# A change to a kernel

A Trainium2 kernel in raw Bass. Each change is traced through the code before it is run; then its result is given, and at the end why.

## The inputs

From the reference program:

~~~python
D_MODEL = 1024
BATCH = 1
SEQ = 256
DEPTH = 2
GRID_W = 64
NA_HEADS = 8
NA_HEAD_DIM = 64
NA_WIDTH = NA_HEADS * NA_HEAD_DIM
NA_KH_MAX = 8
NA_KW = 16
FN_GROUPS = 8
FN_GROUP_DIM = 64
FN_WIDTH = FN_GROUPS * FN_GROUP_DIM
LRU_BLOCKS = 8
LRU_BLOCK_DIM = 64
LRU_WIDTH = LRU_BLOCKS * LRU_BLOCK_DIM
LRU_C = 8.0
CONV_W = 4
CONV_PAD_LEFT = 2
N_BRANCH = 3
BRANCH_WIDTH = 512
SPLITS = [NA_WIDTH, 2 * NA_WIDTH, 3 * NA_WIDTH, 3 * NA_WIDTH + FN_WIDTH,
          3 * NA_WIDTH + FN_WIDTH + LRU_WIDTH, 3 * NA_WIDTH + FN_WIDTH + 2 * LRU_WIDTH]
IN_COLS = 3 * NA_WIDTH + FN_WIDTH + 2 * LRU_WIDTH + N_BRANCH * D_MODEL
D_FF = 3 * D_MODEL
N_EXPERTS = 8
TOP_K = 2
D_FF_EXPERT = D_FF // TOP_K
N_DENSE = (DEPTH + 1) // 2
N_MOE = DEPTH // 2
RMS_EPS = 1e-6
kernel_name = 'hybrid_na_fnet_rglru_moe_encoder'
_drawn_inputs = setup_inputs
def setup_inputs(seed: int = 0) -> dict:
    key = jax.random.key(seed)
    ks = jax.random.split(key, 24)
    f32 = jnp.float32
    def nrm(kk, shape, scale):
        return jax.random.normal(kk, shape, f32) * scale
    a_c = jax.random.uniform(ks[11], (DEPTH, 2, LRU_WIDTH), f32, 0.9, 0.999)
    a_base = a_c ** (1.0 / LRU_C)
    lru_lambda = jnp.log(a_base) - jnp.log1p(-a_base)
    return {
        'x': nrm(ks[0], (BATCH, SEQ, D_MODEL), 1.0),
        'norm_mix_g': 1.0 + nrm(ks[1], (DEPTH, D_MODEL), 0.02),
        'w_in': nrm(ks[2], (DEPTH, D_MODEL, IN_COLS), D_MODEL ** -0.5),
        'b_in': nrm(ks[3], (DEPTH, IN_COLS), 0.02),
        'na_rpb': nrm(ks[4], (DEPTH, NA_HEADS, 2 * NA_KH_MAX - 1, 2 * NA_KW - 1), 0.02),
        'conv_w': nrm(ks[5], (DEPTH, CONV_W, LRU_WIDTH), CONV_W ** -0.5),
        'conv_b': nrm(ks[6], (DEPTH, LRU_WIDTH), 0.02),
        'lru_wa': nrm(ks[7], (DEPTH, 2, LRU_BLOCKS, LRU_BLOCK_DIM, LRU_BLOCK_DIM), LRU_BLOCK_DIM ** -0.5),
        'lru_ba': nrm(ks[8], (DEPTH, 2, LRU_WIDTH), 0.02),
        'lru_wx': nrm(ks[9], (DEPTH, 2, LRU_BLOCKS, LRU_BLOCK_DIM, LRU_BLOCK_DIM), LRU_BLOCK_DIM ** -0.5),
        'lru_bx': nrm(ks[10], (DEPTH, 2, LRU_WIDTH), 0.02),
        'lru_lambda': lru_lambda,
        'w_branch': nrm(ks[12], (DEPTH, N_BRANCH, BRANCH_WIDTH, D_MODEL), BRANCH_WIDTH ** -0.5),
        'w_out': nrm(ks[13], (DEPTH, D_MODEL, D_MODEL), D_MODEL ** -0.5),
        'norm_ffn_g': 1.0 + nrm(ks[14], (DEPTH, D_MODEL), 0.02),
        'ffn_w_gu': nrm(ks[15], (N_DENSE, D_MODEL, 2 * D_FF), D_MODEL ** -0.5),
        'ffn_w_down': nrm(ks[16], (N_DENSE, D_FF, D_MODEL), D_FF ** -0.5),
        'router_w': nrm(ks[17], (N_MOE, D_MODEL, N_EXPERTS), D_MODEL ** -0.5),
        'moe_w_gu': nrm(ks[18], (N_MOE, N_EXPERTS, D_MODEL, 2 * D_FF_EXPERT), D_MODEL ** -0.5),
        'moe_w_down': nrm(ks[19], (N_MOE, N_EXPERTS, D_FF_EXPERT, D_MODEL), D_FF_EXPERT ** -0.5),
        'final_g': 1.0 + nrm(ks[20], (D_MODEL,), 0.02),
    }
def setup_inputs(seed=0):
    import zlib
    import numpy as np
    out = dict(_drawn_inputs(seed))
    spreads = {}
    factors = {'na_rpb': 14.599, 'lru_ba': 26.001, 'lru_bx': 7.631, 'final_g': 8.692}
    for name, (base, spread) in spreads.items():
        noise = np.random.default_rng([zlib.crc32(name.encode()), seed]).standard_normal(out[name].shape)
        drawn = base * np.exp(spread * noise) if base else spread * noise
        out[name] = __import__('jax').numpy.asarray(drawn.astype(out[name].dtype))
    for name, factor in factors.items():
        out[name] = (out[name] * factor).astype(out[name].dtype)
    return out
~~~

## The kernel

This version passes the check below. Parts that the changes do not touch are left out, as marked.

~~~python
import math
from contextlib import ExitStack
import numpy as np
import concourse.bass as bass
from concourse import mybir
F32 = mybir.dt.float32
F32R = mybir.dt.float32r
U32 = mybir.dt.uint32
I32 = mybir.dt.int32
ALU = mybir.AluOpType
ACT = mybir.ActivationFunctionType
AX_X = mybir.AxisListType.X
GELU_C = math.sqrt(2 / math.pi)
P = 128
SEQ, D = 256, 1024
TT = SEQ // P
KC = D // P
GRID_W = 64
ROWS = SEQ // GRID_W
HEADS, HD = 8, 64
KH_MAX, KW = 8, 16
BR = 512
BC = BR // P
IN_COLS = 3 * BR + BR + 2 * BR + 3 * D
D_FF = 3 * D
E, FE = 8, D_FF // 2
# ... lines 27 to 32 left out
RAW_MOE = 18
RH = 4
CUT, CUT_MOE = 512, 704
AHEAD = RH - 1
# ... lines 37 to 46 left out
FE_STEPS = FE // 512
U_EX = 12 * FE_STEPS
BASE_MIX = [0, U_MIX + U_FF]
BASE_FF = U_MIX
BASE_MOE = 2 * U_MIX + U_FF
AT_F1, AT_F2, AT_LF, AT_LB, AT_GELU, AT_ATT = 8, 12, 16, 25, 34, 28
AT_CONV = 9
AT_MASK = (14, 16, 18, 20)
UNITS_ATT = [(hp, t) for hp in range(HEADS // 2) for t in range(TT)]
# ... lines 56 to 59 left out
def constants():
# ... lines 61 to 71 left out
    col = i % GRID_W
    start = np.clip(col - KW // 2, 0, GRID_W - KW)
# ... lines 74 to 84 left out
def build(nc, x, norm_mix_g, w_in, b_in, rpb, conv_w, conv_b, lru_wa, lru_ba, lru_wx, lru_bx,
          lru_lambda, w_branch, w_out, norm_ffn_g, ffn_w_gu, ffn_w_down, router_w, moe_w_gu,
          moe_w_down, final_g, consts, out):
    with ExitStack() as ctx:
# ... lines 89 to 104 left out
        rows_in = gflat[:, 5 * D:5 * D + 2 * P].rearrange("p (a b) -> p a b", a=2)
# ... lines 106 to 110 left out
        N_BIAS, N_UX = HEADS * BT_SLOTS * GRID_W, BC * (SEQ + 4)
# ... lines 112 to 122 left out
        col = sb("col", [P, 192])
# ... lines 124 to 131 left out
        eps_t = sb("eps_t", [P, 1])
        ps = ctx.enter_context(nc.psum_tensor("ps", [P, 8, 512], F32))
        ux_in = ux_t[:, :, 2:2 + SEQ]
        cflat = conv_t[:, :, :].rearrange("p c s -> p (c s)")
        ident = cst[:, C_ID:C_ID + P]
        tri = cst[:, C_TRI:C_TRI + P]
        ones = cst[:, C_ONE:C_ONE + P]
        NB = IN_COLS // P
        O_CW = 2 * NB
# ... lines 141 to 143 left out
        O_LAM = O_BX + 4 * BC
        N_COL = O_LAM + 4 * BC
# ... lines 146 to 148 left out
        table_in = small[:, 6:7]
# ... lines 150 to 176 left out
        vec_t, col_ok, lam_act, col2_ok, zeroed = sem("vec_t"), sem("col_ok"), sem("lam_act"), sem("col2_ok"), sem("zeroed")
# ... lines 178 to 207 left out
        def place(u):
            if u < BASE_MOE:
                return raw[:, u % RAW, :], raw_full[u % RAW], 16 * (u // RAW + 1)
            turn, j = (u - BASE_MOE) // RAW_MOE, (u - BASE_MOE) % RAW_MOE
            if j < RAW:
                return raw[:, (BASE_MOE + j) % RAW, :], raw_full[(BASE_MOE + j) % RAW], 16 * ((BASE_MOE + j) // RAW + turn + 1)
            return mix[:, UNIT * (j - RAW):UNIT * (j - RAW + 1)], mix_full[j - RAW], 16 * (turn + 1)
        block = ctx.enter_context(nc.Block())
        @block.sync
        def _(sp):
            def load(base, k, src, i=0, per=0):
                u = base + k
                ring = RAW_MOE if u >= BASE_MOE else RAW
                dst, arrived, _ = place(u)
                if u >= ring:
                    sp.wait_ge(lo_dve, i * per + (u - ring + 1))
                    sp.wait_ge(lo_pool, i * per + (u - ring + 1))
                sp.dma_start(dst.rearrange("p (k n) -> p k n", k=src.shape[1]), src).then_inc(arrived, 16)
            def square(w, r, c):
                return w[256 * r:256 * r + 256, 512 * c:512 * c + 512].rearrange("(k p) n -> p k n", p=P)
# ... lines 228 to 240 stand in the diff
                                      [[1, GRID_W], [P, BT_SLOTS], [1, GRID_W]])
                        sp.dma_start(bias_t[r * GRID_W:(r + 1) * GRID_W, hd * BT_SLOTS:(hd + 1) * BT_SLOTS, :],
                                     src).then_inc(bias_in, 16)
            def load_vectors():
                sp.dma_start(rows_in[0:2 * NB, 0, :], b_in.rearrange("l (j p) -> (l j) p", p=P)).then_inc(vec_in, 16)
                r = 0
                for src, n in ((conv_w.rearrange("l t (m p) -> (l t m) p", p=P), O_CB - O_CW),
                               (conv_b.rearrange("l (m p) -> (l m) p", p=P), 2 * BC),
                               (lru_ba.rearrange("l d (m p) -> (l d m) p", p=P), 4 * BC),
                               (lru_bx.rearrange("l d (m p) -> (l d m) p", p=P), 4 * BC),
                               (lru_lambda.rearrange("l d (m p) -> (l d m) p", p=P), 4 * BC)):
                    sp.dma_start(rows_in[r:r + n, 1, :], src).then_inc(vec_in, 16)
                    r += n
                sp.dma_start(cst[:, P:], consts[:, P:]).then_inc(const_in, 16)
                sp.dma_start(rw[:, :, :], router_w[0].rearrange("(c p) e -> p c e", p=P)).then_inc(rw_in, 16)
            def mixer(l):
                if l:
                    sp.wait_ge(s_max, NA * l)
                    sp.wait_ge(lru_ps, 2 * l)
                k = 0
# ... lines 261 to 267 stand in the diff
                for dg, b in BRANCHES:
                    for r in range(2):
                        load(BASE_MIX[l], k, square(w_branch[l, b], r, dg))
                        k += 1
                for r in range(U_OUT):
                    load(BASE_MIX[l], k, wide(w_out[l], r))
                    k += 1
            def dense():
                gu, down = ffn_w_gu[0], ffn_w_down[0]
                for r in range(4):
                    load(BASE_FF, r, square(gu, r, 0))
                for r in range(4):
                    load(BASE_FF, 4 + r, square(gu, r, FF_STEPS))
                with sp.Fori(0, FF_STEPS - 1) as i:
                    for half in range(2):
                        for r in range(4):
# ... lines 284 to 286 left out
                    for r in range(4):
                        src = down[bass.ds(i * 512 + r * P, P), :].rearrange("(k p) n -> p k n", p=P)
                        load(BASE_FF + 8, 8 + r, src, i, 12)
                for r in range(4):
                    load(BASE_FF, U_FF - 4 + r, wide(down, 4 * (FF_STEPS - 1) + r))
            def experts(p):
                base = BASE_MOE + p * E * U_EX
# ... lines 294 to 296 left out
                with sp.Fori(0, E) as e:
                    k = 0
                    gu, dn = moe_w_gu[0, e], moe_w_down[0, e]
                    for what, s in (("gu", 0), ("gu", 1), ("dn", 0), ("gu", 2), ("dn", 1), ("dn", 2)):
                        if what == "gu":
                            for c in (s, FE_STEPS + s):
                                for r in range(4):
                                    load(base, k, square(gu, r, c), e, U_EX)
                                    k += 1
                        else:
                            for r in range(4):
                                load(base, k, wide(dn, 4 * s + r), e, U_EX)
# ... lines 309 to 325 left out
        def _(pool):
            def lo(base, k, i=0, per=0):
                u = base + k
                cut = CUT_MOE if base >= BASE_MOE else CUT
                pool.wait_ge(hi_done, i * per + (u + 1))
                pool.tensor_tensor(w_lo[:, u % RH, cut:], place(u)[0][:, cut:],
                                   w_hi[:, u % RH, cut:].bitcast(F32), ALU.subtract).then_inc(lo_pool, 1)
# ... lines 333 to 336 left out
            def mask_tables(l, hp):
                pool.wait_ge(const_in, 16)
                pool.wait_ge(bias_in, 16 * 2 * (HEADS * l + 2 * hp + 2))
# ... lines 340 to 343 left out
            def mixer(l):
                for k in range(U_MIX):
# ... lines 346 to 351 left out
                    lo(BASE_MIX[l], k)
            def dense():
                for k in range(8):
                    lo(BASE_FF, k)
                load_row(norm_mix_g, D, normed, 2 * TT * 2)
                with pool.Fori(0, FF_STEPS - 1) as i:
                    for k in range(12):
                        lo(BASE_FF + 8, k, i, 12)
                for k in range(4):
                    lo(BASE_FF + U_FF - 4, k)
            def experts(p):
                with pool.Fori(0, E) as e:
                    for k in range(U_EX):
                        lo(BASE_MOE + p * E * U_EX, k, e, U_EX)
# ... lines 366 to 380 left out
        def _(act):
            links = [0]
            def link(ins):
                links[0] += 1
                ins.then_inc(act_link, 1)
                act.wait_ge(act_link, links[0])
            def hi(base, k, i=0, per=0):
                u = base + k
                ring = RAW_MOE if u >= BASE_MOE else RAW
                src, arrived, count = place(u)
                act.wait_ge(arrived, 16 * (per // ring) * i + count)
                if u >= RH:
                    act.wait_ge(unit_used, i * per + (u - RH + 1))
                act.activation(w_hi[:, u % RH, :], src, ACT.Copy).then_inc(hi_done, 1)
            def norm(n):
                if n == 0:
                    act.wait_ge(eps_ok, 1)
                link(act.activation(table_in, eps_t[:, 0:1], ACT.Sqrt))
                for t in range(TT):
                    if n == 0:
                        act.wait_ge(x_in[t], 16)
                    else:
                        act.wait_ge(h_ready, TT * (n - 1) + t + 1)
                    act.activation(junk[:, t, :], h[:, t, :], ACT.Square, accum_out=ss[:, t:t + 1]).then_inc(squares, 1)
                    act.wait_ge(squares, TT * n + t + 1)
                    act.activation(rms[:, t:t + 1], ss[:, t:t + 1], ACT.Sqrt, scale=1.0 / D,
                                   bias=eps_t[:, 0:1]).then_inc(rms_ok, 1)
            def norm_hi(n):
                for b in range(4):
                    act.wait_ge(xt_ps, 4 * n + b + 1)
                    act.activation(xhf[:, 512 * b:512 * b + 512], ps[:, 4 + b, :], ACT.Copy).then_inc(xh_ok, 1)
            def mixer(l):
                B = BASE_MIX[l]
                if l == 0:
                    norm(0)
                for k in range(AHEAD):
                    hi(B, k)
                if l:
                    norm(2 * l)
                norm_hi(2 * l)
# ... lines 421 to 427 stand in the diff
                    if l == 0 and k == 8:
                        act.wait_ge(col2_ok, 1)
                        act.wait_ge(zeroed, 1)
                    n = k // 4 - 1
                    if k <= U_IN and k % 4 == 0 and n >= 0 and ACT_EVACS[n]:
                        g = GROUPS[n]
                        act.wait_ge(unit_used, group_end(l, n))
                        b0 = 2 * (n % 2)
                        bc = l * NB + 4 * g
                        if g == Q:
                            for m in range(2):
                                i = act.activation(q_t[:, m, :], ps[:, b0, SEQ * m:SEQ * m + SEQ], ACT.Identity,
                                                   scale=SCALE, bias=col2[:, O_BQ + 4 * l + m:O_BQ + 4 * l + m + 1])
                        elif g in (K, UX, UG):
                            for m in range(2):
                                dst = {K: k_t[:, m, :], UX: ux_t[:, m, 2:2 + SEQ],
                                       UG: ug_t[:, SEQ * m:SEQ * m + SEQ]}[g]
                                i = act.activation(dst, ps[:, b0, SEQ * m:SEQ * m + SEQ], ACT.Identity,
                                                   bias=col[:, bc + m:bc + m + 1])
# ... lines 447 to 453 left out
                    if k == AT_F1:
# ... lines 455 to 461 left out
                    for d, at in ((0, AT_LF), (1, AT_LB)):
# ... lines 463 to 482 left out
                        if k == at + 4:
                            act.wait_ge(lru_dec, 2 * (2 * l + d) + 1)
                            for m in range(BC):
                                o = (2 * l + d) * BC + m
                                i = act.activation(lru[:, 0, SEQ * m:SEQ * m + SEQ], lru[:, 0, SEQ * m:SEQ * m + SEQ],
                                                   ACT.Exp, scale=col2[:, O_NSP + o:O_NSP + o + 1],
# ... lines 489 to 507 left out
                    if 0 <= j < NA:
                        act.wait_ge(s_max, NA * l + j + 1)
                        for hh in range(2):
                            ins = act.activation(p_t[:, j % 2, hh, :], p_t[:, j % 2, hh, :], ACT.Exp,
# ... lines 512 to 529 left out
            def dense():
                B = BASE_FF
                for k in range(AHEAD):
                    hi(B, k)
                norm(1)
                norm_hi(1)
                def silu(n, g_end, i=0):
# ... lines 537 to 539 left out
                    for b in range(2):
                        act.activation(silu_t[:, 512 * b:512 * b + 512], ps[:, b, :], ACT.Silu).then_inc(silu_ok, 1)
                for k in range(AHEAD, 8):
                    hi(B, k)
                silu(1, B + 4)
                with act.Fori(0, FF_STEPS - 1) as i:
                    for k in range(12):
                        hi(B + 8, k, i, 12)
# ... lines 548 to 552 left out
                for k in range(4):
# ... lines 554 to 556 left out
                    hi(B + U_FF - 4, k)
            def experts(p):
                B = BASE_MOE + p * E * U_EX
                ff = E * FE_STEPS
                def silu(e, s):
                    act.wait_ge(unit_used, e * U_EX + (B + (4, 12, 24)[s]))
                    act.wait_ge(prod_ok, e * FE_STEPS + (ff_count(p, 0, s) - 1))
                    act.activation(silu_t[:, 0:512], ps[:, 2 * (s % 2), :], ACT.Silu).then_inc(silu_ok, 1)
# ... lines 565 to 571 left out
                def rows_hi(n, e):
                    act.wait_ge(unit_used, e * U_EX + (B + (E * U_EX if n % (E + 1) == 0 else 0)))
                    for b in range(2):
                        ins = act.activation(ys_h[:, 512 * b:512 * b + 512], ps[:, 4 + b, :], ACT.Copy,
                                             scale=slot_w)
                        ins.then_inc(ysh_ok, 1)
                def product_hi(e, s):
                    act.wait_ge(at_ps, e * FE_STEPS + at_count(p, s))
                    o = 2048 + 512 * (s % 2)
                    act.activation(yhf[:, o:o + 512], ps[:, 2 * (s % 2), :], ACT.Copy).then_inc(ah_ok, 1)
                if p == 0:
                    for t in range(TT):
                        act.wait_ge(normed, 2 * (TT * 3 + t + 1))
                        act.activation(yhf[:, D * t:D * t + D], gflat[:, D * t:D * t + D], ACT.Copy).then_inc(hnh_ok, 1)
                        if t == 0:
                            for b in range(2):
# ... lines 588 to 605 stand in the diff
                            product_hi(e, 0)
                        if k == 12 + AHEAD:
                            silu(e, 1)
                        if k == 16 + AHEAD:
                            act.wait_ge(gt_ps, e + (E * p + 1))
                            act.activation(gt_t[:, :, :].rearrange("p t s -> p (t s)"), ps[:, 6, 0:2 * P], ACT.Copy)\
                               .then_inc(gt_ok, 1)
                            act.activation(slot_w, ps[:, 6, 2 * P:2 * P + 1], ACT.Copy).then_inc(gt_ok, 1)
                        if k == 20 + AHEAD:
                            product_hi(e, 1)
                        if k == 24 + AHEAD:
                            silu(e, 2)
                        if k == 25 + AHEAD:
# ... lines 619 to 626 stand in the diff
            mixer(1)
            norm(3)
            experts(0)
            act.wait_ge(cnt_ok, 1)
            most = act.value_load(cnt_i[0:1, 0:1], min_val=0, max_val=SEQ)
            with act.If(most > FIRST_SLOTS):
                experts(1)
            norm(4)
        @block.vector
        def _(dve):
            links = [0]
            def link(ins):
                links[0] += 1
                ins.then_inc(dve_link, 1)
                dve.wait_ge(dve_link, links[0])
            def lo(base, k, i=0, per=0):
                u = base + k
                cut = CUT_MOE if base >= BASE_MOE else CUT
                dve.wait_ge(hi_done, i * per + (u + 1))
                dve.tensor_tensor(w_lo[:, u % RH, 0:cut], place(u)[0][:, 0:cut],
                                  w_hi[:, u % RH, 0:cut].bitcast(F32), ALU.subtract).then_inc(lo_dve, 1)
            def norm(n):
                for t in range(TT):
                    dve.wait_ge(rms_ok, TT * n + t + 1)
                    link(dve.reciprocal(rinv[:, t:t + 1], rms[:, t:t + 1]))
                    if t == 0:
                        dve.wait_ge(row_in, 16 * ({0: 0, 1: 2, 2: 3, 3: 5, 4: 6}[n] + 1))
                    for half in range(2):
                        q = slice(512 * half, 512 * half + 512)
                        ins = dve.scalar_tensor_tensor(out=hn[:, t, q], in0=h[:, t, q], scalar=rinv[:, t:t + 1],
                                                       in1=row[:, q], op0=ALU.mult, op1=ALU.mult)
                        if n < 4:
                            ins.then_inc(normed, 1)
                    if n == 4:
                        ins.then_inc(out_ok, 1)
            def norm_lo(n):
                for b in range(4):
                    dve.wait_ge(xh_ok, 4 * n + b + 1)
                    dve.tensor_tensor(xlf[:, 512 * b:512 * b + 512], ps[:, 4 + b, :],
                                      xhf[:, 512 * b:512 * b + 512].bitcast(F32), ALU.subtract).then_inc(xl_ok, 1)
            def add_acc(n, end):
                for t in range(TT):
                    if t == 0:
                        dve.wait_ge(acc_first, n)
                    else:
                        dve.wait_ge(unit_used, end)
                    for half in range(2):
                        ins = dve.tensor_tensor(h[:, t, 512 * half:512 * half + 512], ps[:, 4 + 2 * t + half, :],
                                                h[:, t, 512 * half:512 * half + 512], ALU.add)
                    ins.then_inc(h_ready, 1)
# ... lines 677 to 684 stand in the diff
                                      SCALE, None, ALU.mult)
                    dve.tensor_scalar(col2[:, O_GB + 24 * l:O_GB + 24 * l + 24],
                                      col[:, l * NB + 4 * GATE0:l * NB + 4 * GATE0 + 24], 0.5, None, ALU.mult)
                dve.tensor_scalar(lam_w[:, 5, :], col[:, O_LAM:O_LAM + 16], -1.0, 0.0, ALU.mult, ALU.max).then_inc(col_ok, 1)
            def set_up_decay():
                dve.wait_ge(lam_act, 1)
                link(dve.tensor_scalar(lam_w[:, 2, :], lam_w[:, 1, :], 2.0, None, ALU.add))
                link(dve.reciprocal(lam_w[:, 2, :], lam_w[:, 2, :]))
                link(dve.tensor_tensor(lam_w[:, 2, :], lam_w[:, 2, :], lam_w[:, 1, :], ALU.mult))
                link(dve.tensor_tensor(lam_w[:, 3, :], lam_w[:, 2, :], lam_w[:, 2, :], ALU.mult))
                link(dve.tensor_scalar(lam_w[:, 4, :], lam_w[:, 3, :], 1.0 / 19, None, ALU.mult))
                for odd in range(17, 1, -2):
                    link(dve.scalar_tensor_tensor(out=lam_w[:, 4, :], in0=lam_w[:, 4, :], scalar=1.0 / odd,
                                                  in1=lam_w[:, 3, :], op0=ALU.add, op1=ALU.mult))
                link(dve.scalar_tensor_tensor(out=lam_w[:, 4, :], in0=lam_w[:, 4, :], scalar=1.0, in1=lam_w[:, 2, :],
                                              op0=ALU.add, op1=ALU.mult))
                link(dve.scalar_tensor_tensor(out=lam_w[:, 4, :], in0=lam_w[:, 4, :], scalar=2.0, in1=lam_w[:, 5, :],
                                              op0=ALU.mult, op1=ALU.add))
                dve.tensor_scalar(col2[:, O_SP:O_SP + 16], lam_w[:, 4, :], 4.0, None, ALU.mult)
# ... lines 704 to 720 stand in the diff
                        g = GROUPS[n]
                        dve.wait_ge(unit_used, group_end(l, n))
                        b0 = 2 * (n % 2)
                        bc = l * NB + 4 * g
                        if g in (UF, V):
                            dve.wait_ge(row_in, 16 * (3 * l + 2))
                            for t in range(TT):
                                dst = uf_t[:, BR * t:BR * t + BR] if g == UF else v_t[:, t, :]
                                off = BR if g == UF else 0
                                i = dve.tensor_tensor(dst, ps[:, b0 + t, :], row[:, off:off + BR], ALU.add)
                            i.then_inc(evac_d, 1)
                        else:
                            for m in range(2, 4):
                                src = ps[:, b0 + 1, SEQ * (m - 2):SEQ * (m - 2) + SEQ]
                                if g == Q:
                                    i = dve.tensor_scalar(q_t[:, m, :], src, col[:, bc + m:bc + m + 1], SCALE,
                                                          ALU.add, ALU.mult)
                                else:
# ... lines 739 to 742 left out
                                    i = dve.tensor_scalar(dst, src, col[:, bc + m:bc + m + 1], None, ALU.add)
                            i.then_inc(evac_d, 1)
                    if AT_CONV <= k < AT_CONV + 4:
# ... lines 746 to 751 left out
                        for m in range(BC):
                            w = col[:, O_CW + (4 * l + tap) * BC + m:O_CW + (4 * l + tap) * BC + m + 1]
                            src = ux_t[:, m, tap:tap + SEQ]
                            if tap == 0:
                                o = O_CB + l * BC + m
                                i = dve.tensor_scalar(conv_t[:, m, :], src, w, col[:, o:o + 1], ALU.mult, ALU.add)
# ... lines 758 to 764 left out
                    if k == AT_F1:
# ... lines 766 to 896 left out
                if l == 0:
                    for k in range(AHEAD):
                        lo(BASE_FF, k)
# ... lines 900 to 913 left out
            def dense():
                B = BASE_FF
                norm(1)
                norm_lo(1)
                for k in range(AHEAD, 8):
                    lo(B, k)
                with dve.Fori(0, FF_STEPS - 1) as i:
                    for k in range(12):
                        lo(B + 8, k, i, 12)
# ... lines 923 to 926 left out
                for k in range(4):
# ... lines 928 to 930 left out
                    lo(B + U_FF - 4, k)
                for k in range(AHEAD):
                    lo(BASE_MIX[1], k)
# ... lines 934 to 941 left out
            def experts(p):
                B = BASE_MOE + p * E * U_EX
                def product_rows(s, e):
                    dve.wait_ge(unit_used, e * U_EX + (B + (8, 16, 28)[s]))
                    dve.wait_ge(silu_ok, e * FE_STEPS + ff_count(p, 0, s))
                    dve.wait_ge(prod_ok, e * FE_STEPS + (ff_count(p, 0, s) - 1))
                    if s or p:
                        dve.wait_ge(at_ps, e * FE_STEPS + (at_count(p, s) - 1))
                    dve.tensor_tensor(prod_t[:, 0:512], ps[:, 2 * (s % 2) + 1, :], silu_t[:, 0:512],
                                      ALU.mult).then_inc(prod_ok, 1)
# ... lines 952 to 967 left out
                        dve.scalar_tensor_tensor(out=ys_l[:, 512 * b:512 * b + 512], in0=ps[:, 4 + b, :], scalar=slot_w,
                                                 in1=ys_h[:, 512 * b:512 * b + 512].bitcast(F32), op0=ALU.mult,
                                                 op1=ALU.subtract).then_inc(ysl_ok, 1)
                def scatter_add(n, e, qs=range(4)):
                    for q in qs:
                        t, half = q // 2, q % 2
                        dve.wait_ge(sc_ps, e * 4 + (4 * (n - 1) + q + 1))
                        dve.tensor_tensor(h[:, t, 512 * half:512 * half + 512], ps[:, (6, 7, 4, 5)[q], :],
                                          h[:, t, 512 * half:512 * half + 512], ALU.add).then_inc(sc_add, 1)
                if p == 0:
                    for b in range(2):
                        dve.wait_ge(xt_ps, 4 * 3 + 2 + b + 1)
                        dve.tensor_copy(xt_full[:, 1024 + 512 * b:1024 + 512 * b + 512], ps[:, 6 + b, :])\
                            .then_inc(xt_d, 1)
                    link(dve.memset(gt_t[:, :, :].bitcast(F32), 0.0))
# ... lines 983 to 1001 stand in the diff
                            scatter_add((E + 1) * p + 1, e, (range(0, 2), range(2, 4))[k - 12])
                        if k == 14:
                            product_lo(0, e)
                        if k == 19:
                            product_rows(1, e)
                        if k == 23:
                            dve.wait_ge(gt_ps, e + (E * p + 1))
                            build_g(p, e + 1)
                            product_lo(1, e)
# ... lines 1011 to 1020 stand in the diff
            def route():
                link(dve.memset(small[:, 80:152], 0.0))
                dve.wait_ge(lg_ps, 1)
                dve.tensor_copy(p_t[0:E, 0, 0, :], ps[0:E, 0, 0:SEQ]).then_inc(lg_row, 1)
                dve.wait_ge(lg_t, 1)
                link(dve.tensor_copy(logit, ps[:, 1, 0:TT * E].rearrange("p (t e) -> p t e", t=TT)))
                for t in range(TT):
                    i = dve.max(top8[:, t, :], logit[:, t, :])
                link(i)
                for t in range(TT):
                    i = dve.max_index(idx[:, t, :], top8[:, t, :], logit[:, t, :])
                link(i)
                link(dve.tensor_copy(idxf[:, :, 0:2], idx[:, :, 0:2]))
                for t in range(TT):
                    for j, oh in enumerate((oh1, oh2)):
# ... lines 1036 to 1057 left out
            dve.memset(eps_t[:, :], EPS).then_inc(eps_ok, 1)
# ... lines 1059 to 1061 left out
            norm(3)
# ... lines 1063 to 1068 left out
            norm(4)
        @block.tensor
        def _(pe):
            mm = pe.matmul
            def mm3(dst, ah, al, bh, bl, first, last):
                mm(dst, ah, bh, start=first, stop=False, skip_group_check=True)
                mm(dst, ah, bl, start=False, stop=False, skip_group_check=True)
                return mm(dst, al, bh, start=False, stop=last, skip_group_check=True)
# ... lines 1077 to 1081 left out
            def unit_columns(base, k, r, banks, xs, width, i=0, per=0, last=None):
                wh, wl = split(base, k, i, per)
                for kk in range(2):
                    for m in range(4):
# ... lines 1086 to 1089 left out
                        ins = mm3(dst, wh[:, o:o + P], wl[:, o:o + P], xs[0][:, width * c:width * c + width],
                                  xs[1][:, width * c:width * c + width],
                                  first=(c == 0 and at % 512 == 0), last=(last == c))
                ins.then_inc(unit_used, 1)
                return ins
            def unit_tokens(base, k, r, banks, i=0, per=0):
                wh, wl = split(base, k, i, per)
                for kk in range(2):
                    for t in range(TT):
                        c = 2 * r + kk
                        ins = mm3(ps[:, banks + t, :], xh[:, c, P * t:P * t + P], xl[:, c, P * t:P * t + P],
                                  wh[:, 512 * kk:512 * kk + 512], wl[:, 512 * kk:512 * kk + 512],
                                  first=(c == 0), last=(c == KC - 1))
                ins.then_inc(unit_used, 1)
            def unit_wide(base, k, a_h, a_l, tiles, first, last, i=0, per=0):
                wh, wl = split(base, k, i, per)
                for t in range(tiles):
                    for half in range(2):
                        ins = mm3(ps[:, 4 + 2 * t + half, :], a_h[:, P * t:P * t + P], a_l[:, P * t:P * t + P],
                                  wh[:, 512 * half:512 * half + 512], wl[:, 512 * half:512 * half + 512],
                                  first=first, last=last)
                    if last and t < tiles - 1:
                        ins.then_inc(acc_first, 1)
                ins.then_inc(unit_used, 1)
            def norm(n):
                for t in range(TT):
                    for c in range(KC):
                        if c % (KC // 2) == 0:
                            pe.wait_ge(normed, 2 * (TT * n + t) + c // (KC // 2) + 1)
                        at = SEQ * (c % 2) + P * t
                        ins = pe.transpose(ps[:, 4 + c // 2, at:at + P], hn[:, t, P * c:P * c + P], ident)
                        if t == TT - 1 and c % 2:
                            ins.then_inc(xt_ps, 1)
            def mixer(l):
# ... lines 1124 to 1135 stand in the diff
                        pe.wait_ge(evac_d, evacs(DVE_EVACS, l, 0))
                        pe.wait_ge(xl_ok, 8 * l + 4)
                        for m in range(BC):
                            for t in range(TT):
                                at = C_DFT + SEQ * t
                                ins = mm(ps[:, 4 + m, 0:SEQ], uf_t[:, BR * t + P * m:BR * t + P * m + P],
                                         cst[:, at:at + SEQ], start=(t == 0), stop=(t == TT - 1))
                        ins.then_inc(f1_ps, 1)
                    if k == AT_F2:
                        pe.wait_ge(ut_a, l + 1)
                        pe.wait_ge(ut_d, l + 1)
                        for m in range(BC):
                            for s, (c0, c1) in enumerate(((0, P + 1), (P + 1, SEQ))):
                                ins = mm(ps[:, 4 + m // 2, SEQ * (m % 2) + c0:SEQ * (m % 2) + c1],
                                         cst[:, C_CC + P * s:C_CC + P * s + P], lru[:, 0, SEQ * m + c0:SEQ * m + c1],
# ... lines 1151 to 1193 left out
                    if 2 <= j < NA + 2:
# ... lines 1195 to 1197 left out
                        for hh in range(2):
                            for kt in range(TT):
                                at = SEQ * hh + P * kt
                                ins = pe.transpose(ps[:, 7, at:at + P], p_t[:, j % 2, hh, P * kt:P * kt + P], ident)
                        ins.then_inc(pt_ps, 1)
                    if k < U_IN:
                        n, r = k // 4, k % 4
                        if r == 0:
# ... lines 1206 to 1208 left out
                            elif l and n == 0:
# ... lines 1210 to 1214 left out
                        else:
                            unit_columns(B, k, r, 2 * (n % 2), (xhf, xlf), SEQ, last=KC - 1)
                    elif k < U_IN + U_BR:
# ... lines 1218 to 1226 left out
                        unit_columns(B, k, r, 2 * (n % 2), (yhf[:, 1024 * br:1024 * br + 1024], ylf[:, 1024 * br:1024 * br + 1024]),
                                     SEQ, last=BC - 1)
# ... lines 1229 to 1233 left out
            def dense():
                B = BASE_FF
                norm(1)
                def gate_up(B, n, i=0, per=0):
                    for k in range(8):
# ... lines 1239 to 1244 left out
                        unit_columns(B, k, k % 4, 2 * (k // 4), (xhf, xlf), SEQ, i, per, last=KC - 1)
                def down(B, n, first, last, i=0, per=0):
                    for k in range(4):
                        if k % 2 == 0:
                            pe.wait_ge(al_ok, 2 * i + (2 * n - 1 + k // 2))
                        unit_wide(B, k, yh[:, k, :], yl[:, k, :], TT, first and k == 0, last and k == 3, i, per)
                gate_up(B, 1)
                gate_up(B + 8, 2)
                down(B + 16, 1, True, False)
                with pe.Fori(0, FF_STEPS - 2) as i:
                    gate_up(B + 20, 3, i, 12)
                    down(B + 28, 2, False, False, i, 12)
                down(B + U_FF - 4, FF_STEPS, False, True)
# ... lines 1258 to 1265 left out
            def turn_rows(n, e):
                pe.wait_ge(xr_a, e + n)
                pe.wait_ge(xr_d, e + n)
                for c in range(KC):
                    ins = pe.transpose(ps[:, 6 + c // 4, P * (c % 4):P * (c % 4) + P], xrow[:, P * c:P * c + P], ident)
# ... lines 1271 to 1280 left out
            def route():
# ... lines 1282 to 1289 left out
                for t in range(TT):
                    ins = pe.transpose(ps[:, 1, E * t:E * t + E], p_t[0:E, 0, 0, P * t:P * t + P], ident[0:E, 0:E])
# ... lines 1292 to 1298 left out
            def experts(p):
                B = BASE_MOE + p * E * U_EX
# ... lines 1301 to 1308 left out
                def gate_up(k0, s, e, ks=range(8)):
                    for k in ks:
# ... lines 1311 to 1315 left out
                        wh, wl = split(B, k0 + k, e, U_EX)
                        for kk in range(2):
                            c = 2 * (k % 4) + kk
                            ins = mm3(ps[:, 2 * (s % 2) + k // 4, :], xg_h[:, P * c:P * c + P], xg_l[:, P * c:P * c + P],
                                      wh[:, 512 * kk:512 * kk + 512], wl[:, 512 * kk:512 * kk + 512],
                                      first=(c == 0), last=(c == KC - 1))
                        ins.then_inc(unit_used, 1)
                def turn_product(s, e):
                    pe.wait_ge(prod_ok, e * FE_STEPS + ff_count(p, 0, s))
                    for m in range(4):
                        ins = pe.transpose(ps[:, 2 * (s % 2), P * m:P * m + P], prod_t[:, P * m:P * m + P], ident)
                    ins.then_inc(at_ps, 1)
                def down(k0, s, e, ks=range(4)):
                    pe.wait_ge(al_ok, e * FE_STEPS + ff_count(p, 0, s))
                    if s == 0:
                        pe.wait_ge(ysl_ok, e * 2 + 2 * (n0 + 1))
                    for k in ks:
                        o = 2048 + 512 * (s % 2) + P * k
                        unit_wide(B, k0 + k, yhf[:, o:o + P], ylf[:, o:o + P], 1, s == 0 and k == 0,
                                  s == FE_STEPS - 1 and k == 3, e, U_EX)
                with pe.Fori(0, E) as e:
                    gate_up(0, 0, e)
                    scatter(n0 + 1, e)
                    gate_up(8, 1, e, range(3))
                    turn_product(0, e)
                    gate_up(8, 1, e, range(3, 8))
                    pe.wait_ge(sc_add, e * 4 + 4 * (n0 + 1))
                    for t in range(TT):
                        pe.transpose(ps[:, 6, P * t:P * t + P], g_t[:, t, :].bitcast(F32), ident)
                    for t in range(TT):
                        ins = mm(ps[:, 6, 2 * P:2 * P + 1], g_t[:, t, :].bitcast(F32), comb[:, t, bass.ds(e, 1)],
                                 start=(t == 0), stop=(t == TT - 1))
                    ins.then_inc(gt_ps, 1)
                    down(16, 0, e)
                    turn_product(1, e)
                    gate_up(20, 2, e, range(5))
                    pe.wait_ge(gt_ok, e * 2 + 2 * (E * p + 1))
# ... lines 1353 to 1361 stand in the diff
            mixer(0)
            dense()
            mixer(1)
            norm(3)
            route()
            experts(0)
            pe.wait_ge(cnt_ok, 1)
            most = pe.value_load(cnt_i[0:1, 0:1], min_val=0, max_val=SEQ)
            with pe.If(most > FIRST_SLOTS):
                experts(1)
_INS = ["x", "norm_mix_g", "w_in", "b_in", "na_rpb", "conv_w", "conv_b", "lru_wa", "lru_ba", "lru_wx", "lru_bx",
        "lru_lambda", "w_branch", "w_out", "norm_ffn_g", "ffn_w_gu", "ffn_w_down", "router_w", "moe_w_gu",
        "moe_w_down", "final_g"]
def kernel(**inputs):
    import concourse.bacc as _bacc
# ... lines 1377 to 1392 left out
~~~

## The check

Each version is built for the chip and then run in the instruction-level simulator with its race detector on. The run must end, and the outputs must be finite and agree with the reference within bounds. A version can fail by a data race, a semaphore race, a deadlock, NaN or inf, wrong values, a read of memory that it has not written, or a refusal by the build. The simulator fills memory that was never written with NaN and refuses most reads of bytes that still belong to an earlier tile.

## Change 1, to the kernel above

~~~diff
--- before.py
+++ after.py
@@ -228,13 +228,13 @@
             def wide(w, r):
                 return w[P * r:P * r + P, :].rearrange("(k p) n -> p k n", p=P)
             def load_tables(l, k):
-                if k < 4:
+                if 0 <= k < 4:
                     g, hh = k // 2, k % 2
                     w = (lru_wa, lru_wx)[g]
                     for d in range(2):
                         sp.dma_start(wlru[hh * HD:(hh + 1) * HD, d, g, :, :],
                                      w[l, d, hh::2, :, :].rearrange("m c o -> c m o")).then_inc(wlru_in, 16)
-                elif k < 4 + HEADS:
+                elif 4 <= k < 4 + HEADS:
                     hd = k - 4
                     for r in range(2):
                         src = bass.AP(rpb.tensor, ((l * HEADS + hd) * (2 * KH_MAX - 1) + KH_MAX - ROWS + 1 - r) * P,
@@ -261,7 +261,7 @@
                 for g in GROUPS:
                     for r in range(4):
                         load(BASE_MIX[l], k, square(w_in[l], r, g))
-                        load_tables(l, k)
+                        load_tables(l, k - 4)
                         k += 1
                         if l == 0 and k == 3:
                             load_vectors()
@@ -421,7 +421,7 @@
                 for k in range(U_MIX):
                     if k + AHEAD < U_MIX:
                         hi(B, k + AHEAD)
-                    if l == 0 and k == 1:
+                    if l == 0 and k == 4:
                         act.wait_ge(col_ok, 1)
                         link(act.activation(lam_w[:, 0, :], col[:, O_LAM:O_LAM + 16], ACT.Abs))
                         act.activation(lam_w[:, 1, :], lam_w[:, 0, :], ACT.Exp, scale=-1.0).then_inc(lam_act, 1)
@@ -588,18 +588,23 @@
                                 act.wait_ge(xt_ps, 4 * 3 + b + 1)
                                 act.activation(xt_full[:, 512 * b:512 * b + 512], ps[:, 4 + b, :],
                                                ACT.Copy).then_inc(xt_a, 1)
-                    act.activation(table_in, eps_t[:, 0:1], ACT.Exp)
+                    link(act.activation(table_in, eps_t[:, 0:1], ACT.Exp))
+                    for k in range(AHEAD):
+                        hi(B, k)
                     act.wait_ge(lg_d, 1)
                     act.activation(wtop[:, :, 2:3], wtop[:, :, 1:2], ACT.Exp).then_inc(w2_ok, 1)
+                else:
+                    for k in range(AHEAD):
+                        hi(B, k)
+                link(act.activation(table_in, eps_t[:, 0:1], ACT.Silu))
                 gather_rows((E + 1) * p, 0)
                 gather_hi((E + 1) * p, 0)
                 act.wait_ge(slot_zero, p + 1)
-                with act.Fori(0, E) as e:
-                    for k in range(AHEAD):
-                        hi(B, k, e, U_EX)
+                def turn(e, last):
                     rows_hi((E + 1) * p + 1, e)
-                    for k in range(AHEAD, U_EX):
-                        hi(B, k, e, U_EX)
+                    for k in range(AHEAD, U_EX + AHEAD):
+                        if k < U_EX or not last:
+                            hi(B, k, e, U_EX)
                         if k == 4 + AHEAD:
                             silu(e, 0)
                         if k == 11 + AHEAD:
@@ -619,8 +624,11 @@
                             gather_rows((E + 1) * p + 1, e)
                         if k == 28 + AHEAD:
                             gather_hi((E + 1) * p + 1, e)
-                        if k == 29 + AHEAD:
+                        if k == 30 + AHEAD:
                             product_hi(e, 2)
+                with act.Fori(0, E - 1) as e:
+                    turn(e, False)
+                turn(E - 1, True)
                 rows_hi((E + 1) * (p + 1), 0)
             mixer(0)
             dense()
@@ -677,8 +685,8 @@
             def set_up_columns():
                 dve.wait_ge(const_in, 16)
                 dve.wait_ge(vec_t, 1)
-                dve.tensor_copy(col[:, 0:2 * NB], ps[:, 2, 0:2 * NB])
-                link(dve.tensor_copy(col[:, 2 * NB:N_COL], ps[:, 3, 0:N_COL - 2 * NB]))
+                dve.tensor_copy(col[:, 0:2 * NB], ps[:, 4, 0:2 * NB])
+                link(dve.tensor_copy(col[:, 2 * NB:N_COL], ps[:, 5, 0:N_COL - 2 * NB]))
                 dve.tensor_scalar(col2[:, O_HBA:O_HBA + 32], col[:, O_BA:O_BA + 32], 0.5, None, ALU.mult)
                 for l in range(2):
                     dve.tensor_scalar(col2[:, O_BQ + 4 * l:O_BQ + 4 * l + 4], col[:, l * NB + 4 * Q:l * NB + 4 * Q + 4],
@@ -704,17 +712,17 @@
                 dve.tensor_scalar(col2[:, O_NSP:O_NSP + 16], lam_w[:, 4, :], -4.0, None, ALU.mult).then_inc(col2_ok, 1)
             def mixer(l):
                 B = BASE_MIX[l]
+                norm(2 * l)
                 if l == 0:
                     for k in range(AHEAD):
                         lo(B, k)
-                norm(2 * l)
                 norm_lo(2 * l)
                 for k in range(U_MIX):
                     if k + AHEAD < U_MIX:
                         lo(B, k + AHEAD)
-                    if l == 0 and k == 1:
+                    if l == 0 and k == 4:
                         set_up_columns()
-                    if l == 0 and k == 2:
+                    if l == 0 and k == 5:
                         set_up_decay()
                     n = k // 4 - 1
                     if k <= U_IN and k % 4 == 0 and n >= 0 and DVE_EVACS[n]:
@@ -983,19 +991,23 @@
                     dve.wait_ge(hnh_ok, 2)
                     dve.tensor_tensor(ylf[:, D:2 * D], gflat[:, D:2 * D], yhf[:, D:2 * D].bitcast(F32),
                                       ALU.subtract).then_inc(hnl_dve, 1)
+                    lo(B, 0)
                     route()
                 build_g(p, 0)
                 if p == 0:
                     route_weights()
                 dve.memset(slot_w, 0.0).then_inc(slot_zero, 1)
+                for k in range(1 if p == 0 else 0, AHEAD):
+                    lo(B, k)
                 gather_rows((E + 1) * p, 0)
                 gather_lo((E + 1) * p, 0)
-                with dve.Fori(0, E) as e:
-                    for k in range(AHEAD):
-                        lo(B, k, e, U_EX)
+                def turn(e, last):
                     rows_lo((E + 1) * p + 1, e)
-                    for k in range(AHEAD, U_EX):
-                        lo(B, k, e, U_EX)
+                    for k in range(AHEAD, U_EX + AHEAD):
+                        if k == 31:
+                            product_rows(2, e)
+                        if k < U_EX or not last:
+                            lo(B, k, e, U_EX)
                         if k == 11:
                             product_rows(0, e)
                         if k in (12, 13):
@@ -1011,10 +1023,12 @@
                         if k == 28:
                             gather_rows((E + 1) * p + 1, e)
                         if k == 31:
-                            product_rows(2, e)
                             gather_lo((E + 1) * p + 1, e)
-                        if k == 32:
+                        if k == 33:
                             product_lo(2, e)
+                with dve.Fori(0, E - 1) as e:
+                    turn(e, False)
+                turn(E - 1, True)
                 rows_lo((E + 1) * (p + 1), 0)
                 scatter_add((E + 1) * (p + 1), 0)
                 dve.wait_ge(sc_add, 4 * (E + 1) * (p + 1))
@@ -1124,12 +1138,12 @@
                 B = BASE_MIX[l]
                 norm(2 * l)
                 for k in range(U_MIX):
-                    if l == 0 and k == 1:
+                    if l == 0 and k == 4:
                         pe.wait_ge(vec_in, 16 * 6)
-                        pe.transpose(ps[:, 2, 0:2 * NB], rows_in[0:2 * NB, 0, :], ident[0:2 * NB, 0:2 * NB])
+                        pe.transpose(ps[:, 4, 0:2 * NB], rows_in[0:2 * NB, 0, :], ident[0:2 * NB, 0:2 * NB])
                         n = N_COL - 2 * NB
-                        pe.transpose(ps[:, 3, 0:n], rows_in[0:n, 1, :], ident[0:n, 0:n]).then_inc(vec_t, 1)
-                    if l == 0 and k == 4:
+                        pe.transpose(ps[:, 5, 0:n], rows_in[0:n, 1, :], ident[0:n, 0:n]).then_inc(vec_t, 1)
+                    if l == 0 and k == AT_F1:
                         pe.wait_ge(col_ok, 1)
                         pe.wait_ge(const_in, 16)
                     if k == AT_F1:
@@ -1353,9 +1367,9 @@
                     gather(n0 + 2, e)
                     gate_up(20, 2, e, range(5, 8))
                     turn_rows(n0 + 2, e)
-                    down(28, 1, e, range(1))
+                    down(28, 1, e, range(2))
                     turn_product(2, e)
-                    down(28, 1, e, range(1, 4))
+                    down(28, 1, e, range(2, 4))
                     down(32, 2, e)
                 scatter(n0 + E + 1, 0)
             pe.wait_ge(ident_in, 16)
~~~

### Trace

1. Hunks in order.
 - SP `load_tables`: guards `0 <= k < 4` and `4 <= k < 4 + HEADS`, called with `k - 4`; touches `wlru`, `bias_t`, `wlru_in`, `bias_in`.
 - ACT mixer: the `lam_w` block moves from k 1 to k 4 (`col_ok`, `lam_act`).
 - ACT experts: `table_in` Exp linked; AHEAD `hi` calls moved before the loop; a new linked Silu on `table_in`; body becomes `turn`, with `hi` for k 3..38; `product_hi(e, 2)` at k 33; last trip peeled.
 - DVE: `set_up_columns` reads banks 4 and 5; `norm` goes before `lo`; set-up at k 4, decay at k 5.
 - DVE experts: `lo` preloads; body `turn`; `product_rows(2)` before `lo(31)`; `product_lo(2)` at k 33.
 - PE mixer: vector transposes at k 4 into banks 4 and 5; the `col_ok`/`const_in` waits move to `AT_F1` = 8.
 - PE experts: `down(28, 1)` is split 2 + 2 around `turn_product(2, e)`.

2. Tables. Calls now carry -4, -3, ... . The lower bounds discard the negatives, so k = 4..15 issues the same 4 `wlru` pieces and 8 bias heads. Each DMA adds the same 16, so semaphore totals are the same. The layer-1 waits on `s_max` and `lru_ps` still stand before the loop. The move closes.

3. Banks 4 and 5 at k 4. Does PE overwrite transposed activations that are still being read? `norm_hi` and `norm_lo` read banks 4..7. Units 0..3 consume all eight chunks, unit r using chunks 2r and 2r+1 from bank 4+r. The exact waits before these units are in left-out lines, but their operands `xhf`/`xlf` are produced by those very reads, with `xl_ok` issued after each. With unit 3 ahead of k 4 in PE order, all four reads precede it if those operands are ordered at all. The next writer, F1 at k 8, has `pe.wait_ge(col_ok, 1)` in front; `col_ok` follows both copies (the second is linked). No collision appears.

4. Cycle check at k 4. PE waits `vec_in` 96, from six DMAs issued by SP after load 3. DVE has already done `lo(7)` and waits for `vec_t`; ACT has done `hi(7)` and waits for `col_ok`. PE needs nothing later from either before the transposes. ACT then signals `lam_act`, and DVE takes it at k 5. ACT's `col2_ok` wait at k 8 is after that. Bias readers: ACT's evacuations come after its `col_ok` wait at k 4, and DVE's come after its own linked copy. All close.

5. DVE `norm` before `lo` at layer 0: `norm(0)` needs `rms_ok`, which ACT produces in its own `norm(0)` before any `hi`. Nothing in it needs `lo`. Closed.

6. Weight ring in the experts. `FE_STEPS` = 3, so `U_EX` = 36; 36 % 4 = 0 and 36 % 18 = 0. Before the loop 3 units; seven trips of 36 (k 3..38); the last trip 33 (k 3..35): 3 + 252 + 33 = 288 = 8 · 36. For k = 36, `place` gives turn 2 and j 0, so the count rises by two turns over k = 0. At trip i the wait adds `16 * 2 * i`, hence trip 0's k 36 equals trip 1's k 0. The free-slot wait for k 36 is `unit_used` 33 units into the expert, reachable. Pool still runs k 0..35 per trip, with the same absolute counts. The ring closes.

7. End of an expert. PE uses units 28 and 29, then transposes product 2. It needs `product_rows(2)`, which DVE issues at k 31 before `lo(31)`, with units through 27 used. `lo(28)`, `lo(29)` and `lo(30)` are earlier in DVE order. ACT reaches `product_hi(2)` after `hi(33)`, whose slot wait is 30 units; that is met just before the transpose. Unit 30 has its `hi` and `lo` already. DVE's `product_lo(2)` after `lo(33)` needs `hi(33)`, available. In a middle trip, `rows_hi` waits for e · 36 units, met when the prior expert's down ends, and the three `hi` calls ahead of it wait for at most 35 of those. No cycle.

8. The new links on ACT. `link` does `links[0] += 1`, `ins.then_inc(act_link, 1)` and `act.wait_ge(act_link, links[0])`. `links[0]` is a Python counter advanced while the program is built; `act_link` advances only when an instruction runs. The Exp link is inside `if p == 0`, which always runs. The Silu link, `link(act.activation(table_in, eps_t[:, 0:1], ACT.Silu))`, is outside the `if`/`else`, so it is built for p = 0 and for p = 1.

9. Is p = 1 always executed? The caller is `with act.If(most > FIRST_SLOTS):` around `experts(1)`, followed unconditionally by `norm(4)`. The first line of `norm(4)` is `link(act.activation(table_in, eps_t[:, 0:1], ACT.Sqrt))`. Let N be the count after `experts(0)`. Building `experts(1)` raises the counter to N + 1, and `norm(4)` waits for N + 2. With the branch skipped, only the Sqrt increments, to N + 1. ACT would wait for ever: no other printed instruction increments `act_link`, and the printed lines between the `If` and `norm(4)` contain no compensation. Before the change the printed p = 1 path on ACT contained no `link`, so the counts agreed on both paths.

10. Which path do the inputs take? `FIRST_SLOTS` is in left-out lines. The pass geometry uses P = 128 slots per expert: `xg_h[:, P * c:P * c + P]`, one tile in `down`, and two passes cover SEQ = 256. So 128 is the natural value, though not printed. 256 tokens with TOP_K 2 over 8 experts average 64 per expert. The router weights are unscaled Gaussians, so more than 128 for one expert would need half of all tokens to choose it. Skipping is by far the more likely path. If the branch ran, the counter would agree.

11. Consequence when skipped: ACT stops before the Square and `rms_ok` of `norm(4)`. DVE's `norm(4)` then waits on `rms_ok` for ever and `out_ok` never rises. Other engines do not feed `act_link`.

12. Weighing. The bank move, set-up order, weight ring and product reordering close on printed lines, apart from the left-out unit waits in step 3. The single fault is the build-time link count raised inside a conditional: certain whenever `most <= FIRST_SLOTS`, which the expected routing gives. The forecast is a hang of ACT at the first link of the final norm.

Verdict before the run: it deadlocks (chance of passing: 14 in 100).

### Result

The version deadlocked.

~~~text
DeadlockException: Deadlock detected!
simulate(): machine quiescent with 6 timeline(s) still parked — deadlock:
  The program has branches, so an instruction said to be still to come may never run.
  Core 0: ACT is stuck at I-3830 (EventSemaphore, just before kernel.py:404): act_link (Sem216) is 8 and must be >= 9. ACT I-3438 (Activation, kernel.py:599) would have added 1, but ACT has gone past it and it hasn't run.
  Core 0: SP is stuck at I-1357 (DMACopy, kernel.py:323): out_ok (Sem213) is 0 and must be >= 1. DVE I-5719 (TensorScalarPtr, kernel.py:664) would add 1, but comes 3 instructions after I-5715, where DVE is stuck; 1 more instruction would add to it.
  Core 0: PL is stuck at I-11272 (EventSemaphore): barrier_Pool_Activation_PE_DVE_SP_gather (Sem96) is 1 and must be >= 4. SP I-11269 (Drain, just after kernel.py:323) would add 1, but comes 3 instructions after I-1357, where SP is stuck; 2 more instructions would add to it.
  Core 0: DVE is stuck at I-5715 (Reciprocal, kernel.py:659): rms_ok (Sem140) is 8 and must be >= 9. ACT I-3833 (Activation, kernel.py:406) would add 1, but comes 2 instructions after I-3830, where ACT is stuck; 1 more instruction would add to it.
  Core 0: PE is stuck at I-11266 (EventSemaphore, just after kernel.py:1293): barrier_Pool_Activation_PE_DVE_SP_release (Sem97) is 0 and must be >= 1. PL I-11273 (EventSemaphore) would add 4, but comes 1 instruction after I-11272, where PL is stuck.
~~~

## Trying a fix

Step 9 found it: `act_link` stands at 8, the final norm's Sqrt wait wants 9, and I-3438 (line 599) is the skipped `experts(1)` copy of the linked Silu. A repair must keep build-time and executed counts equal on both paths; no other printed conditional link shows the slip.

~~~diff
--- before.py
+++ after.py
@@ -597,5 +597,5 @@
                     for k in range(AHEAD):
                         hi(B, k)
-                link(act.activation(table_in, eps_t[:, 0:1], ACT.Silu))
+                act.activation(table_in, eps_t[:, 0:1], ACT.Silu)
                 gather_rows((E + 1) * p, 0)
                 gather_hi((E + 1) * p, 0)
~~~

Without its link the Silu raises no count, so `norm(4)` waits for the same number whether `experts(1)` runs or not. The linked Exp still orders the two table writes in pass 0. The new risk is the unlinked write before the final Sqrt on `table_in`; the passing kernel had the same shape with its unlinked Exp. A fault within `norm(4)` could still be hidden, but that code is unchanged. Chance of passing: 88 in 100.

The patched version passed the check.

The pass confirms the count on the path these inputs take, with `experts(1)` skipped; the run-both-passes path was not exercised, and the patched version was not run on a chip. The patch cures the fault. It keeps the Silu in both passes and gives up only ACT's wait for that write. The change's other hunks were not tested alone.

## Why change 1 failed

A count kept in Python while the program is built must equal the count executed on every path that reaches a later wait on it, so an instruction inside a runtime `If` may not raise it alone when such a wait follows the `If`. The rule comes from `link`; before the change the printed ACT pass 1 held none. A chip would hang too when the branch is skipped: no executed instruction makes the increment. The Trainium skill's "Debugging Trainium Hangs" names unsatisfiable semaphore waits.

The trace in hindsight. Steps 8 and 9 decided it, and the message and the patched version bear them out. Step 10 calls the router weights unscaled, but `setup_inputs` draws `router_w` with scale `D_MODEL ** -0.5`; it is only the later factors that leave them alone. Step 10 also rested on the unprinted `FIRST_SLOTS` and on an estimate of the routing; the message settles that the branch was skipped. Step 3 leaned on left-out unit waits; the patched version, which keeps those lines, shows no fault there in the simulator. Step 4's "load 3" holds only as the third load: `load_vectors` runs when `k` has just become 3, after the load of unit 2 and before that of unit 3, and the verdict does not turn on it.

To carry over. When an edit adds an instruction to a function also called under a runtime `If`, check whether it advances a semaphore count kept in Python, and recount the waits on it after the `If` both for the path where the branch is taken and for the path where it is skipped.
